# A change to a kernel

A Trainium2 kernel in raw Bass. Each change is traced through the code before it is run; then its result is given, and at the end why.

## The inputs

From the reference program:

~~~python
D_MODEL = 1024
BATCH = 1
SEQ = 2048
DEPTH = 2
N_MIXERS = 2
N_ATTN_LAYERS = (DEPTH + 1) // 2
N_REC_LAYERS = DEPTH // 2
HEAD_DIM = 64
N_HEADS = D_MODEL // HEAD_DIM
N_KV_HEADS = 2
GROUP = N_HEADS // N_KV_HEADS
ATTN_WIDTH = N_HEADS * HEAD_DIM
KV_WIDTH = N_KV_HEADS * HEAD_DIM
ATTN_IN = 2 * ATTN_WIDTH + 2 * KV_WIDTH
WINDOW = 128
ATTN_BLOCK = 128
ROPE_THETA = 500000.0
ROPE_DIM = HEAD_DIM // 4
REC_HEADS = 8
REC_KEY_DIM = 128
REC_VALUE_DIM = D_MODEL // REC_HEADS
FORGET_DIM = REC_HEADS * REC_KEY_DIM
REC_WIDTH = REC_HEADS * REC_VALUE_DIM
REC_IN = 2 * FORGET_DIM + 2 * REC_WIDTH
REC_CHUNK = 32
NORM_EPS = 1e-6
DEPTH_2 = 1
D_MIX = D_MODEL
GLA_HEADS = 4
GLA_DK = 64
GLA_DV = 128
GLA_KW = GLA_HEADS * GLA_DK
GLA_VW = GLA_HEADS * GLA_DV
GLA_GATE_RANK = 16
GLA_TAU = 16.0
GLA_CHUNK = 64
RWKV_HEAD = 64
RWKV_W = D_MIX - GLA_VW
RWKV_HEADS = RWKV_W // RWKV_HEAD
RWKV_DECAY_RANK = 64
RWKV_A_RANK = 64
RWKV_GN_EPS = 64e-5
GLA_IN = sum(GLA_SPLITS)
def setup_inputs(seed=0):
    out = dict(first_inputs(seed))
    for name, value in second_inputs(seed + 1).items():
        if name != "x":
            out[name + "_2"] = value
    return out
def setup_inputs(seed=0):
    import zlib
    import numpy as np
    out = dict(_drawn_inputs(seed))
    spreads = {}
    factors = {'attn_sinks': 5.612,
     'rec_gnorm_w': 3.957,
     'gla_gate_bias_2': 4.971,
     'gla_norm_w_2': 4.459,
     'rwkv_w_up_2': 4.257,
     'rwkv_a0_2': 6.77,
     'rwkv_k_k_2': 4.081,
     'rwkv_k_a_2': 3.382,
     'rwkv_ln_w_2': 4.76,
     'rwkv_ln_b_2': 22.312}
    for name, (base, spread) in spreads.items():
        noise = np.random.default_rng([zlib.crc32(name.encode()), seed]).standard_normal(out[name].shape)
        drawn = base * np.exp(spread * noise) if base else spread * noise
        out[name] = __import__('jax').numpy.asarray(drawn.astype(out[name].dtype))
    for name, factor in factors.items():
        out[name] = (out[name] * factor).astype(out[name].dtype)
    return out
~~~

## The kernel

This version passes the check below. Parts that the changes do not touch are left out, as marked.

~~~python
from contextlib import ExitStack
import numpy as np
import concourse.bass as bass
from concourse import mybir
F32 = mybir.dt.float32
F32R = mybir.dt.float32r
I32 = mybir.dt.int32
I8 = mybir.dt.int8
ACT = mybir.ActivationFunctionType
ALU = mybir.AluOpType
AX = mybir.AxisListType
P = 128
T = 2048
D = 1024
NT = T // P
KC = D // P
# ... lines 17 to 33 left out
GLA_Q, GLA_K, GLA_V, GLA_R, GLA_Z = 0, 256, 512, 1024, 1040
# ... lines 35 to 58 left out
def constant_tables():
# ... lines 60 to 71 left out
    phases = {
        "common": {"ident": (s == t), "head_ones": (s // HD == t // HD), "ones": np.ones((P, P))},
        "attention": {"band": np.concatenate([np.where(t > s, 0.0, NEG), np.where(t <= s, 0.0, NEG)], 1),
                      "freq": np.tile(inv.astype(np.float32)[None, :], (P, NT))},
# ... lines 76 to 103 left out
    def did(self, name):
        assert self.names[(self.n - self.base) % len(self.names)] == name, (name, self.names)
        self.n += 1
        return self.sem, self.each
    def by(self, name, unit=0):
        assert unit >= 0, (name, unit)
        return self.sem, self.each * (self.base + unit * len(self.names) + self.names.index(name) + 1)
    def end(self):
        return self.sem, self.each * self.n
class Banks:
    def __init__(self, aps):
        self.aps, self.order, self.place = aps, [], {}
    def take(self, *what):
        i = len(self.order)
        self.order.append(what)
        self.place[what] = self.aps[i % len(self.aps)]
        before = self.order[i - len(self.aps)] if i >= len(self.aps) else None
        return self.place[what], before
    def at(self, *what):
        return self.place[what]
def merge(*streams):
    live = [[gen, 0, count] for gen, count in streams if gen is not None]
    while live:
# ... lines 127 to 141 left out
def act(e, out, a, f, bias=0.0, scale=1.0, accum=None):
    if accum is None:
        return e.activation(out, a, f, bias=bias, scale=scale)
    return e.activation(out, a, f, bias=bias, scale=scale, accum_out=accum)
def product(pe, out, a, b, start, stop):
    pe.matmul(out, a[0], b[0], start=start, stop=False)
    pe.matmul(out, a[0], b[1], start=False, stop=False)
    return pe.matmul(out, a[1], b[0], start=False, stop=stop)
class Core:
    def __init__(self, nc, ctx, ins, spans, at):
        self.nc, self.ctx, self.ins, self.table = nc, ctx, ins, None
        self.pe, self.act, self.dve, self.pool, self.sp = nc.tensor, nc.scalar, nc.vector, nc.gpsimd, nc.sync
        self.every, self.stores, self.known = [], [], {}
        self.bank = [ctx.enter_context(nc.psum_tensor(f"bank{i}", [P, 512], F32))[:, :] for i in range(8)]
# ... lines 156 to 158 left out
        self.hT, self.hT_cut = whole("hT"), self.second_name("hT_cut", KC * T, at_byte, KC)
        at_byte = nc.sbuf_base
        self.oT, self.oT_cut = whole("oT"), self.second_name("oT_cut", KC * T, at_byte, KC)
# ... lines 162 to 231 left out
def turn_rows(k, S, banks, h, tile, half, taken):
    pe = k.pe
    b, before = banks.take(f"h{half}", tile)
    if before is not None:
        pe.wait_ge(*taken(*before))
    for j in range(4):
        c = 4 * half + j
        ins = pe.transpose(b[:, j * P:(j + 1) * P], h[:, c * P:(c + 1) * P], k.c("ident"))
    ins.then_inc(*S["pe"].did(f"t{half}"))
def keep_rows(k, S, banks, nw, tile, half):
    v = k.dve
    v.wait_ge(*S["pe"].by(f"t{half}", tile))
    v.tensor_tensor(k.hT[:, 4 * half:4 * half + 4, tile * P:(tile + 1) * P],
                    banks.at(f"h{half}", tile).rearrange("p (c t) -> p c t", c=4),
                    bc(nw[:, 4 * half:4 * half + 4], 2, P), ALU.mult).then_inc(*S["hT"].did(f"h{half}"))
def attention(k):
# ... lines 248 to 253 left out
    nw, st = k.room(KC), k.room(8)
    b_row, sinks = k.room(QKV), k.room(NH)
    cs, sn = k.room(NT * RH), k.room(NT * RH)
    pos_i = k.oT[:, 6, T // 2:T // 2 + NT].bitcast(I32)
# ... lines 258 to 269 left out
    banks = Banks(k.bank)
    U = 4 * NT
    N = norm_steps(k)
    x_got = [k.loads(f"x{i}_loaded") for i in range(2)]
    b_got, s_got, p_got, t_got = (k.loads(n) for n in ("b_row_loaded", "sinks_loaded", "positions_loaded", "table_loaded"))
    w_got = [k.loads(f"wq{c}_loaded") for c in range(KC)]
# ... lines 276 to 288 left out
    def taken(kind, n):
        at = {"h0": (N["hT"], "h0"), "h1": (N["hT"], "h1"), "g0": (Qv, "b0"), "g1": (Qv, "b1"), "g2": (Qv, "b2"),
# ... lines 291 to 298 left out
    def in_turn(norm, turn, qkv, divide, values, scores):
        for t in range(3):
            norm(t)
        run(qkv(0))
        ahead = None
        for u in range(-2, U + 1):
            step = (u + 2) % 4
            if step == 0:
                ahead = qkv((u + 2) // 4 + 1) if (u + 2) // 4 + 1 < NT else None
            if u + 5 <= NT:
                norm(u + 5)
            if 0 <= u < U:
                turn(u)
            if ahead is not None and step < 3:
                next(ahead)
                next(ahead)
            if -1 <= u < U - 1:
                divide(u + 1)
            if u >= 1:
                values(u - 1)
            if u + 2 < U:
                scores(u + 2)
            if ahead is not None:
                for _ in range((2, 2, 3)[step] if step < 3 else 9):
                    next(ahead, None)
    def no_turn(u):
        pass
    def on_sp():
        def load_x(t):
            if t >= 2:
                sp.wait_ge(*N["dve"].by("scaled", t - 2))
            sp.dma_start(x_at[t % 2], x_in[t * P:(t + 1) * P, :]).then_inc(*x_got[t % 2].did("in"))
        for t in range(2):
            load_x(t)
# ... lines 333 to 337 left out
        for c in range(KC):
            sp.dma_start(wq[:, c], w_in[c * P:(c + 1) * P, 0:QKV]).then_inc(*w_got[c].did("in"))
        for t in range(2, NT):
            load_x(t)
    def on_pe():
        def norm(t):
            if t >= 1:
                pe.wait_ge(*N["dve"].by("scaled", t - 1))
                for half in range(2):
                    turn_rows(k, N, banks, h_at[(t - 1) % 2], t - 1, half, taken)
        def qkv(t):
            for i, (c0, n) in enumerate(((0, 512), (512, 512), (1024, 256))):
                b, before = banks.take(f"g{i}", t)
                if i == 0:
                    pe.wait_ge(*N["hT"].by("h1", t))
                if before is not None:
                    pe.wait_ge(*taken(*before))
                for c in range(KC):
                    if t == 0 and i == 0:
                        pe.wait_ge(*w_got[c].by("in"))
# ... lines 358 to 364 left out
            for half in range(2):
                b, before = banks.take(f"q{half}", t)
                if half == 0:
                    pe.wait_ge(*Qv.by("turned", t))
                if before is not None:
                    pe.wait_ge(*taken(*before))
# ... lines 371 to 374 left out
            b, before = banks.take("k", t)
            pe.wait_ge(*Qv.by("dup", t))
            if before is not None:
                pe.wait_ge(*taken(*before))
# ... lines 379 to 382 left out
        def scores(u):
            t, g, quad, lo = view(u)
# ... lines 385 to 387 left out
            for par in range(2):
                b, before = banks.take(f"s{par}", u)
                if before is not None:
                    pe.wait_ge(*taken(*before))
                pair.append(b)
            for j in range(2):
                for par in range(2):
                    blk = 4 * g + 2 * quad + j
                    rows = slice(64 * par, 64 * par + 64)
                    ins = pe.matmul(pair[par][:, j * 256 + lo:(j + 1) * 256], qT[rows, blk * P:(blk + 1) * P],
                                    k_pair[t % 2][rows, g, lo // P:2, :], start=True, stop=True)
            ins.then_inc(*s_pe.did("s"))
        def turn(u):
            t = u // 4
            pe.wait_ge(*d_v.by("p", u))
            for s in range(0 if t else 1, 2):
                b, before = banks.take(f"t{s}", u)
                if before is not None:
                    pe.wait_ge(*taken(*before))
# ... lines 407 to 409 left out
        def values(u):
            t, g, quad, _ = view(u)
            first = 0 if t else 1
            b, before = banks.take("o", u)
            pe.wait_ge(*t1_a.by("t", u))
            if before is not None:
                pe.wait_ge(*taken(*before))
            pair = probT4(u).rearrange("p s (j r) q -> p s r j q", r=2)
            for par in range(2):
                for s in range(first, 2):
                    ins = pe.matmul(b[64 * par:64 * par + 64, 0:2 * P], v_keep[:, (t - 1 + s) % 3, g * HD:(g + 1) * HD],
                                    pair[:, s, par, :, :], start=(s == first), stop=(s == 1))
            ins.then_inc(*o_pe.did("o"))
        in_turn(norm, turn, qkv, no_turn, values, scores)
    def on_act():
        def rope():
            for i, out in enumerate((sn, cs)):
                a.wait_ge(*rope_v.by(f"r4{i}"))
                act(a, out, k.oT[:, 7, 3 * NT * RH:4 * NT * RH], ACT.Sin).then_inc(*rope_a.did(("sin", "cos")[i]))
        def norm(t):
            if t < NT:
                a.wait_ge(*x_got[t % 2].by("in", t // 2))
                if t >= 2:
                    a.wait_ge(*N["pe"].by("t1", t - 2))
                act(a, h_at[t % 2], x_at[t % 2], ACT.Square,
                    accum=st[:, 4 * (t % 2):4 * (t % 2) + 1]).then_inc(*N["act"].did("sq"))
        def qkv(t):
# ... lines 437 to 441 left out
            act(a, v_keep[:, t % 3, :], x_tile[:, V0:V0 + P], ACT.Copy).then_inc(*Qa.did("v"))
            yield
            for half in range(2):
# ... lines 445 to 447 left out
                act(a, qT[:, half * 512:(half + 1) * 512], banks.at(f"q{half}", t), ACT.Copy).then_inc(*Qa.did(f"q{half}"))
            kv = banks.at("k", t)[:, 0:2 * P].rearrange("p (g t) -> p g t", g=2)
            a.wait_ge(*Qpe.by("k", t))
            act(a, k_pair[t % 2][:, :, 1, :], kv, ACT.Copy)
            act(a, k_pair[(t + 1) % 2][:, :, 0, :], kv, ACT.Copy).then_inc(*Qa.did("k"))
            yield
        def scores(u):
            mx, ng, rs, se, dn, rc = stats(u)
            lo = view(u)[3]
            a.wait_ge(*s_v.by("ng", u))
            for h in range(QUAD):
                e = act(a, prob4(u)[:, h, lo:], prob4(u)[:, h, lo:], ACT.Exp, bias=ng[:, h:h + 1], accum=rs[:, h:h + 1])
# ... lines 460 to 462 left out
        def turn(u):
            for s in range(0 if u >= 4 else 1, 2):
# ... lines 465 to 470 left out
                act(a, probT4(u)[:, s], banks.at(f"t{s}", u).rearrange("p (h q) -> p h q", h=QUAD),
                    ACT.Copy).then_inc(*(t1_a if s else t0_a).did("t"))
        rope()
        in_turn(norm, turn, qkv, no_turn, no_turn, scores)
    def on_pool():
        for t in range(NT):
            s0 = 4 * (t % 2)
            pool.wait_ge(*N["dve"].by("mean", t))
            pool.tensor_tensor(st[:, s0 + 2:s0 + 3], st[:, s0 + 1:s0 + 2], k.eps_col(-0.5), ALU.pow).then_inc(*N["pool"].did("root"))
    def on_dve():
        def rope():
            n = NT * RH
            pos, ang, turn, red = (k.oT[:, 7, i * n:(i + 1) * n] for i in range(4))
            v.wait_ge(*p_got.by("in"))
            v.tensor_copy(pos[:, 0:NT], pos_i).then_inc(*rope_v.did("pos"))
            v.wait_ge(*t_got.by("in"))
            v.wait_ge(*rope_v.by("pos"))
            v.tensor_tensor(ang.rearrange("p (n f) -> p n f", f=RH), freq.rearrange("p (n f) -> p n f", f=RH),
                            bc(pos[:, 0:NT], 2, RH), ALU.mult).then_inc(*rope_v.did("ang"))
            two_pi = 2.0 * np.pi
            hi = float(np.float32(6.28125))
            mid = float(np.round((two_pi - hi) * 2.0 ** 20) / 2.0 ** 20)
            low = float(two_pi - hi - mid)
            magic = float(1.5 * 2.0 ** 23)
            most = float(np.float32(np.pi) - np.float32(1e-6))
            for i, quarter in enumerate((0.0, 0.25)):
# ... lines 497 to 503 left out
                stt(v, red, turn, -hi, ang, ALU.mult, ALU.add).then_inc(*rope_v.did(f"r0{i}"))
# ... lines 505 to 512 left out
        def norm(t):
            s0 = 4 * (t % 2)
            if t < NT:
                v.wait_ge(*N["act"].by("sq", t))
                ts(v, st[:, s0 + 1:s0 + 2], st[:, s0:s0 + 1], 1.0 / D, ALU.mult, EPS, ALU.add).then_inc(*N["dve"].did("mean"))
                v.wait_ge(*N["pool"].by("root", t))
                ts(v, h_at[t % 2], x_at[t % 2], st[:, s0 + 2:s0 + 3], ALU.mult).then_inc(*N["dve"].did("scaled"))
            if t >= 1:
                for half in range(2):
                    keep_rows(k, N, banks, nw, t - 1, half)
        def qkv(t):
            for i, (c0, n) in enumerate(((0, 512), (512, 512), (1024, 256))):
# ... lines 525 to 530 left out
                v.tensor_tensor(x_tile[:, c0:c0 + n], banks.at(f"g{i}", t)[:, 0:n], b_row[:, c0:c0 + n],
# ... lines 532 to 551 left out
        def divide(u):
            mx, ng, rs, se, dn, rc = stats(u)
            lo = view(u)[3]
# ... lines 555 to 559 left out
            for h in range(QUAD):
                d = ts(v, prob4(u)[:, h, lo:], prob4(u)[:, h, lo:], rc[:, h:h + 1], ALU.mult, 0.5, ALU.mult)
            d.then_inc(*d_v.did("p"))
        def values(u):
# ... lines 564 to 566 left out
            v.tensor_copy(k.oT[:, blk:blk + 2, t * P:(t + 1) * P],
                          banks.at("o", u)[:, 0:2 * P].rearrange("p (j q) -> p j q", j=2)).then_inc(*o_v.did("o"))
        def scores(u):
            t, g, quad, lo = view(u)
# ... lines 571 to 575 left out
            for par in range(2):
                for j in range(2):
                    h = 2 * j + par
                    m = v.tensor_tensor_reduce(
                        out=prob4(u)[:, h, lo:], in0=banks.at(f"s{par}", u)[:, j * 256 + lo:(j + 1) * 256],
                        in1=band[:, lo:], scale=HD ** -0.5, scalar=sinks[:, h0 + h:h0 + h + 1],
# ... lines 582 to 586 left out
        v.tensor_copy(nw, k.cols("pre0")).then_inc(*nw_ok.did("set"))
# ... lines 588 to 592 left out
        in_turn(norm, no_turn, qkv, divide, values, scores)
# ... lines 594 to 598 left out
def attention_gate(k):
# ... lines 600 to 608 left out
    bank = lambda n: k.bank[n % 8]
    cols = lambda g: slice(g * G, (g + 1) * G)
    w_got = [k.loads(f"wz{i}_loaded") for i in range(2)]
    w_a, w_p = k.steps("wz_rounded", "hi"), k.steps("wz_rest", "lo")
    h_a, h_v = k.steps("h_rounded", "hi"), k.steps("h_rest", "lo")
    z_pe, z_a = k.steps("z_products", "z"), k.steps("z_tanh", "th")
    b_v, z_v = k.steps("z_bias", "set", "half"), k.steps("z_gated", "u", "o")
    def in_turn(columns, cut, unit):
        columns(0)
        for f in range(KC):
            for g in range(NG):
                if f == 0:
                    cut(g)
                if g == 1 and f + 1 < KC:
                    columns(f + 1)
                unit(f, g, f * NG + g)
    def nothing(*_):
        pass
    def on_sp():
        def columns(f):
            if f >= 2:
                sp.wait_ge(*z_pe.by("z", (f - 1) * NG - 1))
            sp.dma_start(raw[f % 2], k.columns_of(w_in, Z0 + f * P, P)).then_inc(*w_got[f % 2].did("in"))
        in_turn(columns, nothing, nothing)
    def on_pe():
        def unit(f, g, n):
            if g == 0:
                pe.wait_ge(*w_p.by("lo", f))
            if n >= 8:
                pe.wait_ge(*z_v.by("u", n - 8))
            for c in range(KC):
                if f == 0:
                    pe.wait_ge(*h_v.by("lo", g * KC + c))
                ins = product(pe, bank(n), (w_hi[f % 2][:, c, :], w_lo[f % 2][:, c, :]),
                              (h_hi[:, c, cols(g)], k.hT_cut[:, c, cols(g)]), start=(c == 0), stop=(c == KC - 1))
            ins.then_inc(*z_pe.did("z"))
        in_turn(nothing, nothing, unit)
    def on_act():
        def columns(f):
            a.wait_ge(*w_got[f % 2].by("in", f // 2))
            act(a, w_hi[f % 2], raw[f % 2], ACT.Copy).then_inc(*w_a.did("hi"))
        def cut(g):
            for c in range(KC):
                act(a, h_hi[:, c, cols(g)], k.hT[:, c, cols(g)], ACT.Copy).then_inc(*h_a.did("hi"))
        def unit(f, g, n):
            if n == 0:
                a.wait_ge(*b_v.by("half"))
            a.wait_ge(*z_pe.by("z", n))
            if n >= 2:
                a.wait_ge(*z_v.by("o", n - 2))
            k.tanh(th[n % 2], bank(n), bias=hb[:, f:f + 1], scale=0.5).then_inc(*z_a.did("th"))
        in_turn(columns, cut, unit)
    def on_pool():
        def columns(f):
            pool.wait_ge(*w_a.by("hi", f))
            pool.tensor_tensor(w_lo[f % 2], raw[f % 2], w_hi[f % 2], ALU.subtract).then_inc(*w_p.did("lo"))
        in_turn(columns, nothing, nothing)
    def on_dve():
        def cut(g):
            for c in range(KC):
                v.wait_ge(*h_a.by("hi", g * KC + c))
                v.tensor_tensor(k.hT_cut[:, c, cols(g)], k.hT[:, c, cols(g)], h_hi[:, c, cols(g)],
                                ALU.subtract).then_inc(*h_v.did("lo"))
        def unit(f, g, n):
            o = k.oT[:, f, cols(g)]
            v.wait_ge(*z_a.by("th", n))
            stt(v, ub[n % 2], bank(n), zb[:, f:f + 1], o, ALU.add, ALU.mult).then_inc(*z_v.did("u"))
            v.wait_ge(*z_v.by("u", n))
            stt(v, o, th[n % 2], 1.0, ub[n % 2], ALU.add, ALU.mult).then_inc(*z_v.did("o"))
        v.tensor_copy(zb, k.cols("att_zb")).then_inc(*b_v.did("set"))
        v.wait_ge(*b_v.by("set"))
        ts(v, hb, zb, 0.5, ALU.mult).then_inc(*b_v.did("half"))
        in_turn(nothing, cut, unit)
    on_sp()
    on_pe()
    on_act()
    on_pool()
    on_dve()
def finish_layer(k, x_in, x_out, w_out, bias, post_w, next_w, last_w):
    k.phase()
    pe, a, v, pool, sp = k.pe, k.act, k.dve, k.pool, k.sp
    (wo, wo_lo), (_, wo_hi) = ([x.rearrange("p (c n) -> p c n", c=KC) for x in k.room_cut(KC * D)] for _ in range(2))
    rows = [(name, k.room(D), src) for name, src in (("b", bias), ("p", post_w), ("l", last_w)) if src is not None]
    row = {name: at for name, at, _ in rows}
# ... lines 693 to 699 stand in the diff
    stored = [k.loads(f"x{i}_stored") for i in range(2)]
    for s in stored:
        if s not in k.stores:
            k.stores.append(s)
    w_a, w_v = k.steps("wo_rounded", "hi"), k.steps("wo_rest", "lo")
    c_a, c_p = k.steps("o_rounded", "hi"), k.steps("o_rest", "lo")
    nw_ok = k.steps("norm_weights", "set")
    m_pe = k.steps("out_products", "m0", "m1")
    squares = ("sq0", "sq1") if post_w is not None else ("sq1",)
    y_names = ("y0", "y1")
    if bias is not None:
        y_v, y_a = k.steps("out_biased", *y_names), None
    else:
        y_v, y_a = None, k.steps("out_copied", *y_names)
    y_ok = y_v or y_a
    s_a = k.steps("out_squares", *squares)
    s_p = k.steps("out_root", *(f"root{q[2]}" for q in squares))
    s_v = k.steps("out_scaled", *(("mean0", "post") if post_w is not None else ()), "new", "mean1", "o")
    N = {"pe": k.steps("norm_turned", "t0", "t1"), "hT": k.steps("hT_written", "h0", "h1")}
    def taken(kind, n):
# ... lines 720 to 744 stand in the diff
                sp.dma_start(x_out[t * P:(t + 1) * P, :], junk).then_inc(*stored[t % 2].did("in"))
# ... lines 746 to 757 stand in the diff
                if n == 0:
                    pe.wait_ge(*c_p.by("lo", t))
# ... lines 760 to 767 stand in the diff
                ins.then_inc(*m_pe.did(f"m{n}"))
        def rest(t):
# ... lines 770 to 777 stand in the diff
        def rest(t):
            s0, y, x = 8 * (t % 2), y_at[t % 2], x_at[t % 2]
            if y_a is not None:
                for n in range(2):
                    a.wait_ge(*m_pe.by(f"m{n}", t))
                    if t >= 2 and n == 0:
                        a.wait_ge(*s_p.by("root1", t - 2))
                    act(a, y[:, n * 512:(n + 1) * 512], banks.at(f"m{n}", t), ACT.Copy).then_inc(*y_a.did(f"y{n}"))
            if post_w is not None:
                a.wait_ge(*y_ok.by("y1", t))
                if t >= 1:
                    a.wait_ge(*N["pe"].by("t1", t - 1))
# ... lines 790 to 799 stand in the diff
            pool.tensor_tensor(part(k.oT_cut, t), part(k.oT, t), part(k.hT_cut, t), ALU.subtract).then_inc(*c_p.did("lo"))
        def root(t, which):
            s0 = 8 * (t % 2) + 4 * which
            pool.wait_ge(*s_v.by(f"mean{which}", t))
            pool.tensor_tensor(st[:, s0 + 2:s0 + 3], st[:, s0 + 1:s0 + 2], k.eps_col(-0.5),
                               ALU.pow).then_inc(*s_p.did(f"root{which}"))
        def rest(t):
# ... lines 807 to 813 stand in the diff
            v.wait_ge(*s_a.by(f"sq{which}", t))
            ts(v, st[:, s0 + 1:s0 + 2], st[:, s0:s0 + 1], 1.0 / D, ALU.mult, EPS, ALU.add).then_inc(*s_v.did(f"mean{which}"))
        def rest(t):
            s0, y, x = 8 * (t % 2), y_at[t % 2], x_at[t % 2]
            if y_v is not None:
                for n in range(2):
                    v.wait_ge(*m_pe.by(f"m{n}", t))
                    if t >= 2 and n == 0:
                        v.wait_ge(*s_p.by("root1", t - 2))
                    v.tensor_tensor(y[:, n * 512:(n + 1) * 512], banks.at(f"m{n}", t), row["b"][:, n * 512:(n + 1) * 512],
                                    ALU.add).then_inc(*y_v.did(f"y{n}"))
            if post_w is not None:
                mean(t, 0)
                v.wait_ge(*s_p.by("root0", t))
                stt(v, y, y, st[:, s0 + 2:s0 + 3], row["p"], ALU.mult, ALU.mult).then_inc(*s_v.did("post"))
                v.wait_ge(*s_v.by("post", t))
            else:
                v.wait_ge(*y_ok.by("y1", t))
            v.wait_ge(*x_got[t % 2].by("in", t // 2))
            v.tensor_tensor(x, x, y, ALU.add).then_inc(*s_v.did("new"))
            mean(t, 1)
            v.wait_ge(*s_p.by("root1", t))
            if last_w is not None:
                if t >= 1:
                    v.wait_ge(*stored[(t - 1) % 2].by("in", (t - 1) // 2))
                stt(v, junk, x, st[:, s0 + 6:s0 + 7], row["l"], ALU.mult, ALU.mult).then_inc(*s_v.did("o"))
                return
            if t >= 1 and post_w is None:
# ... lines 842 to 848 stand in the diff
        if next_w is not None:
# ... lines 850 to 856 stand in the diff
    on_pool()
    on_dve()
def recurrence(k):
    k.phase()
    nc, pe, a, v, pool, sp = k.nc, k.pe, k.act, k.dve, k.pool, k.sp
    w_in = k.ins["rec_w_in"][0]
    heads = D // RK
    w_at = [k.room_cut(2 * KC * RK) for _ in range(4)]
    raw = [x[0].rearrange("p (s c n) -> p s c n", s=2, c=KC)[:, 0] for x in w_at]
    w_lo, w_hi = ([x[1].rearrange("p (s c n) -> p s c n", s=2, c=KC)[:, s] for x in w_at] for s in range(2))
    q_at, k_at, b_at, z_at, v_at, th_at = (k.rooms(2, G) for _ in range(6))
    tf_at, lg_at = k.room(G), k.room(G)
    d_at, e_at = k.rooms(3, G), k.rooms(3, G)
    sc_at, eb_at, qt_at, kt_at, e0_at = (k.room(G) for _ in range(5))
    state = k.rooms(5, RK)
    o, w = k.spans["recurrence"]
    k.tables["recurrence"] = k.room(w)
    width = LEVELS * G // 2
    sel = k.room(width // 4).bitcast(I8)
    kept = k.room(heads * RK)
    lb = k.room(8 * KC)
    l0, l1, lm, bb, ab, nb = (lb[:, i * KC:(i + 1) * KC] for i in range(6))
    gn = k.room(1)
    fb, kb = Banks(k.bank[0:4]), Banks(k.bank[4:8])
    visits = [(half, h) for half in range(2) for h in range(heads)]
    UN = 2 * len(visits)
    unit = lambda u: (visits[u // 2][1], 2 * visits[u // 2][0] + u % 2)
    hi_of = lambda g: (k.oT_cut if g < NG // 2 else k.hT_cut)[:, :, ((g + NG // 2) % NG) * G:((g + NG // 2) % NG + 1) * G]
    cols = lambda g: slice(g * G, (g + 1) * G)
    view = lambda ap, H: ap.rearrange("p (n a i) -> p n a i", a=2, i=H)
    v4 = lambda ap: split_of(ap, 4)
    w_got = [k.loads(f"wr{i}_loaded") for i in range(4)]
    t_got, sel_got = k.loads("table_loaded"), k.loads("select_loaded")
    w_a = [k.steps(f"wr{i}_rounded", "hi") for i in range(4)]
    w_p = [k.steps(f"wr{i}_rest", "lo") for i in range(4)]
    h_a, h_v = k.steps("h_rounded", "hi"), k.steps("h_rest", "lo")
    set_v = k.steps("bounds_prepared", "sel", "lb0", "lb1", "gn", "half", "max", "x0", "x1", "sum", "rc", "share", "bb", "nb", "least", "ab")
    set_a = k.steps("bounds_exp", "l0", "l1")
    Fpe = k.steps("front_products", "q", "z", "f", "v", "vt")
    Fa = k.steps("front_scalar", "thq", "thz", "thf", "lg", "v", "dx", "vt")
    Fv = k.steps("front_vector", "q", "z", "k", "b", "e1", "e2")
    Fp = k.steps("front_pool", "d")
    Bpe = k.steps("back_products", "diag", *(f"l{l}" for l in range(LEVELS)), "kt", "ds", "o", "norm")
    Ba = k.steps("back_scalar", *(f"dx{l}" for l in range(1, 6)), "dx6", "eb", "dk", "sq", "ln", "rs")
    Bv = k.steps("back_vector", "e1_1", "e2_1", "diag", *(x for l in range(5) for x in (f"e1_{l + 2}", f"e2_{l + 2}", f"s{l}")),
                 "qt", "dk", "s5", "s6", "kt", "st0", "st1", "st2", "st3", "on", "out")
    Bp = k.steps("back_pool", *(f"d{l}" for l in range(1, 7)), "dk")
    def taken_front(kind, u):
        at = {"q": (Fv, "q"), "z": (Fv, "z"), "f": (Fa, "thf"), "v": (Fa, "v"), "vt": (Fa, "vt")}
        s, name = at[kind]
        return s.by(name, u)
    def taken_back(kind, u):
        at = {"diag": (Bv, "diag"), "kt": (Bv, "kt"), "ds": (Bv, "st3"), "o": (Bv, "on"), "norm": (Ba, "ln")}
        s, name = at[kind] if kind in at else (Bv, kind)
        return s.by(name, u)
    def in_turn(front, back):
        run(front(0))
        for u in range(UN):
            merge((front(u + 1) if u + 1 < UN else None, 36), (back(u), 23))
    def piece_due(u, after):
        i = {"q": 2, "z": 0, "f": 3, "v": 1}[after]
        visit = u // 2 + (1 if after != "q" else 0)
        due = u % 2 == 0 and visit >= 1 if after == "q" else u % 2 == 1 and visit < len(visits)
        return (i, visit) if due else (None, None)
    th = lambda u, i: th_at[(3 * u + i) % 2]
    d_of = lambda u, i: d_at[(8 * u + i) % 3]
    e_of = lambda u, i: e_at[(7 * u + i) % 3]
    def on_sp():
        def load(i, visit):
            if visit:
                pe_name = {0: "q", 3: "z", 1: "f", 2: "v"}[i]
                sp.wait_ge(*Fpe.by(pe_name, 2 * visit - 1))
            h = visits[visit][1]
            sp.dma_start(raw[i], k.columns_of(w_in, i * D + h * RK, RK)).then_inc(*w_got[i].did("in"))
        sp.dma_start(k.tables["recurrence"], k.ins["table"][:, o:o + w]).then_inc(*t_got.did("in"))
        sp.dma_start(k.oT[:, 0, 0:width], k.ins["select"]).then_inc(*sel_got.did("in"))
# ... lines 933 to 935 left out
    def on_pe():
        def project(i, name, u):
            h, g = unit(u)
            b, before = fb.take(name, u)
            if u % 2 == 0:
                pe.wait_ge(*w_p[i].by("lo", u // 2))
            if before is not None:
                pe.wait_ge(*taken_front(*before))
            for c in range(KC):
                if h == 0 and i == 0:
                    pe.wait_ge(*h_v.by("lo", g * KC + c))
                ins = product(pe, b, (w_hi[i][:, c, :], w_lo[i][:, c, :]), (hi_of(g)[:, c, :], k.hT_cut[:, c, cols(g)]),
# ... lines 948 to 951 left out
        def front(u):
# ... lines 953 to 961 left out
            b, before = fb.take("vt", u)
# ... lines 963 to 970 left out
        def back(u):
# ... lines 972 to 974 left out
            b, before = kb.take("diag", u)
# ... lines 976 to 983 left out
            for l in range(LEVELS):
# ... lines 985 to 988 left out
                b, before = kb.take(f"s{l}", u)
# ... lines 990 to 1001 left out
            b, before = kb.take("kt", u)
# ... lines 1003 to 1011 left out
            b, before = kb.take("ds", u)
# ... lines 1013 to 1021 left out
            b, before = kb.take("o", u)
# ... lines 1023 to 1038 left out
            b, before = kb.take("norm", u)
# ... lines 1040 to 1045 left out
        in_turn(front, back)
# ... lines 1047 to 1064 left out
    def on_act():
        def split(i, visit):
            if i is not None:
                a.wait_ge(*w_got[i].by("in", visit))
                act(a, w_hi[i], raw[i], ACT.Copy).then_inc(*w_a[i].did("hi"))
# ... lines 1070 to 1073 left out
        def front(u):
            h, g = unit(u)
            if h == 0:
# ... lines 1077 to 1080 left out
                for c in range(KC):
                    act(a, hi_of(g)[:, c, :], k.hT[:, c, cols(g)], ACT.Copy).then_inc(*h_a.did("hi"))
# ... lines 1083 to 1107 left out
            act(a, th(u, 2), fb.at("v", u), ACT.Copy).then_inc(*Fa.did("v"))
# ... lines 1109 to 1112 left out
            act(a, v_at[u % 2], fb.at("vt", u), ACT.Copy).then_inc(*Fa.did("vt"))
# ... lines 1114 to 1151 left out
        in_turn(front, back)
    def on_pool():
        def split(i, visit):
            if i is not None:
                pool.wait_ge(*w_a[i].by("hi", visit))
                pool.tensor_tensor(w_lo[i], raw[i], w_hi[i], ALU.subtract).then_inc(*w_p[i].did("lo"))
# ... lines 1158 to 1210 left out
        in_turn(front, back)
    def on_dve():
        def front(u):
            h, g = unit(u)
            q, kk, b, z = q_at[u % 2], k_at[u % 2], b_at[u % 2], z_at[u % 2]
            if h == 0:
                for c in range(KC):
                    v.wait_ge(*h_a.by("hi", g * KC + c))
                    v.tensor_tensor(k.hT_cut[:, c, cols(g)], k.hT[:, c, cols(g)], hi_of(g)[:, c, :],
                                    ALU.subtract).then_inc(*h_v.did("lo"))
# ... lines 1221 to 1237 left out
        def halves(u, l, e, d, s, first, second):
            H = 1 << l
            e4, d4 = view(e, H), view(d, H)
            v.tensor_tensor(e4[:, :, 0, :], d4[:, :, 0, :], view(k_at[u % 2], H)[:, :, 0, :], ALU.mult).then_inc(*s.did(first))
# ... lines 1242 to 1317 left out
        in_turn(front, back)
# ... lines 1319 to 1324 left out
def gla(k):
# ... lines 1326 to 1328 left out
    fb, kb = Banks(k.bank[0:3]), Banks(k.bank[3:8])
# ... lines 1330 to 1332 left out
    first = {"q": GLA_Q, "k": GLA_K, "v": GLA_V, "z": GLA_Z}
# ... lines 1334 to 1352 left out
    w_got = {name: k.loads(f"gla_{name}_loaded") for name in wide}
# ... lines 1354 to 1373 left out
    def in_turn(front, back):
        run(front(0))
        for u in range(UN):
            merge((front(u + 1) if u + 1 < UN else None, 19), (back(u), 14))
    def on_sp():
        def piece(p, name):
# ... lines 1380 to 1383 left out
            sp.dma_start(w_at[name], k.columns_of(w_in, first[name] + p * n, n)).then_inc(*w_got[name].did("in"))
# ... lines 1385 to 1390 left out
    def on_pe():
# ... lines 1392 to 1397 left out
        def bank(kind, u):
            b, before = fb.take(kind, u)
# ... lines 1400 to 1402 left out
        def back_bank(kind, u):
            b, before = kb.take(kind, u)
# ... lines 1405 to 1407 left out
        def lows():
            pe.wait_ge(*g_got[0].by("in"))
            for g in range(NG):
                b = bank("low", g)
                gen = project(b, wg, 0, g, m=16)
                while True:
                    try:
                        next(gen)
                    except StopIteration as done:
                        done.value.then_inc(*l_pe.did("low"))
                        break
        def front(u):
            p, g = units[u]
            for h in range(2):
                b = bank(f"z{h}", u)
                if g == 0 and h == 0:
                    pe.wait_ge(*w_got["z"].by("in", p))
# ... lines 1425 to 1427 left out
            b = bank("g", u)
# ... lines 1429 to 1433 left out
            for name in "qk":
                b = bank(name, u)
                if g == 0:
                    pe.wait_ge(*w_got[name].by("in", p))
                ins = yield from project(b, w_at[name], 0, g)
                ins.then_inc(*Fpe.did(name))
            if g == 0:
                pe.wait_ge(*w_got["v"].by("in", p))
            for half in range(2):
                b = bank(f"v{half}", u)
# ... lines 1444 to 1501 left out
        in_turn(front, back)
    def on_act():
        def front(u):
# ... lines 1505 to 1529 left out
            for half in range(2):
# ... lines 1531 to 1533 left out
                act(a, vvv(u)[:, 2 * half:2 * half + 2, :], fb.at(f"v{half}", u).rearrange("p (u n) -> p u n", u=2),
                    ACT.Copy).then_inc(*Fa.did(f"v{half}"))
            yield
        def back(u):
            a.wait_ge(*Bpe.by("kt", u))
            act(a, kt_at, kb.at("kt", u), ACT.Copy).then_inc(*Ba.did("kt"))
# ... lines 1540 to 1555 left out
        for g in range(NG):
            a.wait_ge(*l_pe.by("low", g))
            act(a, low[0:16, g * G:(g + 1) * G], fb.at("low", g)[0:16, :], ACT.Copy).then_inc(*l_a.did("low"))
        in_turn(front, back)
# ... lines 1560 to 1563 left out
    def on_dve():
# ... lines 1565 to 1627 left out
        in_turn(front, back)
# ... lines 1629 to 1633 left out
def delta_rule(k):
    k.phase()
    nc, pe, a, v, pool, sp = k.nc, k.pe, k.act, k.dve, k.pool, k.sp
    fb, sb, vb, cb = (Banks(k.bank[2 * i:2 * i + 2]) for i in range(4))
# ... lines 1638 to 1664 left out
    half = lambda i: slice(64 * i, 64 * i + 64)
# ... lines 1666 to 1672 left out
    w_got = [k.loads(f"wd{i}_loaded") for i in range(4)]
# ... lines 1674 to 1694 left out
    def taken(kind, u):
# ... lines 1696 to 1703 left out
    def in_turn(carry, solve, scores, factors, front):
        for i in range(UN + 4):
            at = lambda stream, back: stream(i - back) if 0 <= i - back < UN else None
            merge((at(carry, 4), 5), (at(solve, 3), 10), (at(scores, 2), 7), (at(factors, 1), 6), (at(front, 0), 22))
# ... lines 1708 to 1719 left out
    def on_sp():
# ... lines 1721 to 1724 left out
        for p in range(4):
# ... lines 1726 to 1729 left out
            for i, c0 in enumerate((RW_R, RW_K, RW_V, RW_Z)):
                sp.dma_start(wv[:, i], k.columns_of(w_in, c0 + p * P, P)).then_inc(*w_got[i].did("in"))
    def on_pe():
        mm = pe.matmul
        def bank(ring, kind, u):
            b, before = ring.take(kind, u)
            if before is not None:
                pe.wait_ge(*taken(*before))
# ... lines 1738 to 1744 left out
        def gates():
            pe.wait_ge(*first_got.by("in"))
            for g in range(NG):
                b = bank(fb, "w", g)
# ... lines 1749 to 1751 left out
        def front(u):
            p, g = groups[u]
            cs = slice(g * GD, (g + 1) * GD)
            for i, name in enumerate(("w0", "a0")):
                b = bank(fb, name, u)
# ... lines 1757 to 1764 left out
            for i, name in ((3, "z"), (0, "r"), (1, "k"), (2, "v")):
                b = bank(fb, name, u)
                if g == 0:
                    pe.wait_ge(*w_got[i].by("in", p))
# ... lines 1769 to 1774 left out
        def factors(u):
            yield
            yield
            b = bank(cb, "ss", u)
# ... lines 1779 to 1783 left out
            b = bank(cb, "bn", u)
# ... lines 1785 to 1787 left out
        def halve(l, u, ring, s, came, t1, vec):
            b = bank(ring, f"l{l}a", u)
# ... lines 1790 to 1794 left out
            b = bank(ring, f"l{l}b", u)
# ... lines 1796 to 1803 left out
        def scores(u):
            beta, kappa = beta_at[u % 2], kappa_at[u % 2]
            b = bank(sb, "tr", u)
# ... lines 1807 to 1811 left out
            b2 = [bank(sb, f"m{h}", u) for h in range(2)]
# ... lines 1813 to 1817 left out
            b2 = [bank(sb, f"x{h}", u) for h in "ab"]
# ... lines 1819 to 1824 left out
        def solve(u):
            beta_tm, kappa_tm, v_tm = (tm_at[u % 2][:, i * P:(i + 1) * P] for i in range(3))
            rh3, wu3 = by_h(rh_at[u % 2]), by_h(wu_at)
            b = bank(vb, "lk", u)
# ... lines 1829 to 1836 left out
            b = bank(vb, "wu", u)
# ... lines 1838 to 1843 left out
            b2 = [bank(vb, f"gu{c}", u) for c in range(2)]
# ... lines 1845 to 1852 left out
            b = bank(vb, "ry", u)
# ... lines 1854 to 1859 left out
        def carry(u):
            p, g = groups[u]
            for c in range(2):
                b = bank(cb, f"c{c}", u)
# ... lines 1864 to 1872 left out
            b = bank(cb, "y", u)
# ... lines 1874 to 1880 left out
            b = bank(cb, "mean", u)
# ... lines 1882 to 1884 left out
            b = bank(cb, "var", u)
# ... lines 1886 to 1889 left out
        in_turn(carry, solve, scores, factors, front)
    def on_act():
        def before(kind, first, n):
            s = shift[kind]
            if first:
                return act(a, s[:, 0:1], cols[:, 0:1], ACT.Copy, scale=0.0)
            return act(a, s[:, 0:1], s[:, n:n + 1], ACT.Copy)
        def shifted(kind, b, j, n):
            return act(a, shift[kind][:, 1:n + 1], b[:, 0:n], ACT.Identity, scale=col("mu", j))
        def front(u):
            p, g = groups[u]
            for name, slot, done in (("w0", 0, "gl"), ("a0", 1, "av")):
                a.wait_ge(*Fpe.by(name, u))
                if u:
                    a.wait_ge(*Fv.by(done, u - 1))
# ... lines 1905 to 1944 left out
        def scores(u):
            b = sb.at("tr", u)
            a.wait_ge(*Spe.by("tr", u))
            act(a, by_h(rh_at[u % 2])[:, :, 0:64], by_h(b[:, 0:P]), ACT.Copy).then_inc(*Sa.did("a"))
            act(a, tm_at[u % 2], b[:, P:4 * P], ACT.Copy).then_inc(*Sa.did("tm"))
            for _ in range(7):
                yield
        def solve(u):
            a.wait_ge(*Vpe.by("lk", u))
            act(a, by_h(rh_at[u % 2])[:, :, 64:128], by_h(vb.at("lk", u)[:, 0:P]), ACT.Copy).then_inc(*Va.did("lk"))
# ... lines 1955 to 1957 left out
            act(a, wu_at, vb.at("wu", u)[:, 0:2 * P], ACT.Copy).then_inc(*Va.did("wu"))
# ... lines 1959 to 1961 left out
            act(a, yi_at[u % 2], vb.at("ry", u)[:, P:2 * P], ACT.Copy).then_inc(*Va.did("yi"))
# ... lines 1963 to 1986 left out
        in_turn(carry, solve, scores, factors, front)
# ... lines 1988 to 1993 left out
    def on_dve():
# ... lines 1995 to 2127 left out
        in_turn(carry, solve, scores, factors, front)
# ... lines 2129 to 2154 left out
def kernel(**inputs):
# ... lines 2156 to 2159 left out
    arrays, ins = {}, {}
# ... lines 2161 to 2163 left out
        ins[name] = nc.dram_tensor(f"in_{name}", a.shape, mybir.dt.from_np(a.dtype), kind="ExternalInput").ap()
    positions = np.ascontiguousarray(np.asarray(inputs["positions"]).reshape(NT, P).T)
# ... lines 2166 to 2168 left out
        ins[name] = nc.dram_tensor(name, a.shape, mybir.dt.from_np(a.dtype), kind="ExternalInput").ap()
# ... lines 2170 to 2175 left out
~~~

## The check

Each version is built for the chip and then run in the instruction-level simulator with its race detector on. The run must end, and the outputs must be finite and agree with the reference within bounds. A version can fail by a data race, a semaphore race, a deadlock, NaN or inf, wrong values, a read of memory that it has not written, or a refusal by the build. The simulator fills memory that was never written with NaN and refuses most reads of bytes that still belong to an earlier tile.

## Change 1, to the kernel above

~~~diff
--- before.py
+++ after.py
@@ -693,7 +693,7 @@
     nw = k.room(KC) if next_w is not None else None
     x_at, y_at, junk, st = k.rooms(2, D), k.rooms(2, D), k.room(D), k.room(16)
     part = lambda ap, t: ap[:, :, t * P:(t + 1) * P]
-    banks = Banks(k.bank)
+    banks, hbanks = Banks(k.bank[0:6]), Banks(k.bank[6:8])
     w_got = [k.loads(f"wo{c}_loaded") for c in range(KC)]
     r_got = k.loads("rows_loaded")
     x_got = [k.loads(f"x{i}_loaded") for i in range(2)]
@@ -720,25 +720,32 @@
         if kind[0] == "m":
             return y_ok.by("y" + kind[1], n)
         return N["hT"].by(kind, n)
-    def in_turn(cut, first, rest):
-        cut(0)
-        cut(1)
-        for t in range(NT):
-            if t + 2 < NT:
-                cut(t + 2)
+    AT_ONCE = 3
+    def in_turn(cut, begin, first, rest):
+        for t in range(AT_ONCE):
+            cut(t)
+        begin()
+        done = 0
+        for t in range(AT_ONCE, NT):
+            cut(t)
             first(t)
-            if t:
-                rest(t - 1)
-        rest(NT - 1)
-    def nothing(t):
+            while done < (t - 1 if t > AT_ONCE else 1):
+                rest(done)
+                done += 1
+        for t in range(done, NT):
+            rest(t)
+    def nothing(t=None):
         pass
     def on_sp():
-        def first(t):
+        def load_x(t):
             if t >= 2:
                 sp.wait_ge(*s_v.by("o", t - 2))
                 if last_w is None:
                     sp.wait_ge(*stored[t % 2].by("in", t // 2 - 1))
             sp.dma_start(x_at[t % 2], x_in[t * P:(t + 1) * P, :]).then_inc(*x_got[t % 2].did("in"))
+        def begin():
+            load_x(0)
+            load_x(1)
         def rest(t):
             if last_w is not None:
                 sp.wait_ge(*s_v.by("o", t))
@@ -746,12 +753,27 @@
             else:
                 sp.wait_ge(*s_v.by("new", t))
                 sp.dma_start(x_out[t * P:(t + 1) * P, :], x_at[t % 2]).then_inc(*stored[t % 2].did("in"))
+            if t + 2 < NT:
+                load_x(t + 2)
         for c in range(KC):
             sp.dma_start(wo[:, c, :], w_out[c * P:(c + 1) * P, :]).then_inc(*w_got[c].did("in"))
         for name, at, src in rows:
             sp.dma_start(at, src.unsqueeze(0).broadcast_to([P, D])).then_inc(*r_got.did("in"))
-        in_turn(nothing, first, rest)
+        in_turn(nothing, begin, nothing, rest)
     def on_pe():
+        def begin():
+            held = [[banks.take(f"m{n}", t)[0] for n in range(2)] for t in range(AT_ONCE)]
+            for c in range(KC):
+                pe.wait_ge(*w_v.by("lo", c))
+                for t in range(AT_ONCE):
+                    if c == 0:
+                        pe.wait_ge(*c_p.by("lo", t))
+                    for n in range(2):
+                        ins = product(pe, held[t][n], (part(k.hT_cut, t)[:, c, :], part(k.oT_cut, t)[:, c, :]),
+                                      (wo_hi[:, c, n * 512:(n + 1) * 512], wo_lo[:, c, n * 512:(n + 1) * 512]),
+                                      start=(c == 0), stop=(c == KC - 1))
+                        if c == KC - 1:
+                            ins.then_inc(*m_pe.did(f"m{n}"))
         def first(t):
             for n in range(2):
                 b, before = banks.take(f"m{n}", t)
@@ -760,8 +782,6 @@
                 if before is not None:
                     pe.wait_ge(*taken(*before))
                 for c in range(KC):
-                    if t == 0 and n == 0:
-                        pe.wait_ge(*w_v.by("lo", c))
                     ins = product(pe, b, (part(k.hT_cut, t)[:, c, :], part(k.oT_cut, t)[:, c, :]),
                                   (wo_hi[:, c, n * 512:(n + 1) * 512], wo_lo[:, c, n * 512:(n + 1) * 512]),
                                   start=(c == 0), stop=(c == KC - 1))
@@ -770,8 +790,8 @@
             if last_w is None:
                 pe.wait_ge(*s_v.by("o", t))
                 for half in range(2):
-                    turn_rows(k, N, banks, junk, t, half, taken)
-        in_turn(nothing, first, rest)
+                    turn_rows(k, N, hbanks, junk, t, half, taken)
+        in_turn(nothing, begin, first, rest)
     def on_act():
         def cut(t):
             act(a, part(k.hT_cut, t), part(k.oT, t), ACT.Copy).then_inc(*c_a.did("hi"))
@@ -790,10 +810,11 @@
                 act(a, junk, y, ACT.Square, accum=st[:, s0:s0 + 1]).then_inc(*s_a.did("sq0"))
             a.wait_ge(*s_v.by("new", t))
             act(a, y, x, ACT.Square, accum=st[:, s0 + 4:s0 + 5]).then_inc(*s_a.did("sq1"))
-        for c in range(KC):
-            a.wait_ge(*w_got[c].by("in"))
-            act(a, wo_hi[:, c, :], wo[:, c, :], ACT.Copy).then_inc(*w_a.did("hi"))
-        in_turn(cut, nothing, rest)
+        def begin():
+            for c in range(KC):
+                a.wait_ge(*w_got[c].by("in"))
+                act(a, wo_hi[:, c, :], wo[:, c, :], ACT.Copy).then_inc(*w_a.did("hi"))
+        in_turn(cut, begin, nothing, rest)
     def on_pool():
         def cut(t):
             pool.wait_ge(*c_a.by("hi", t))
@@ -807,7 +828,7 @@
             if post_w is not None:
                 root(t, 0)
             root(t, 1)
-        in_turn(cut, nothing, rest)
+        in_turn(cut, nothing, nothing, rest)
     def on_dve():
         def mean(t, which):
             s0 = 8 * (t % 2) + 4 * which
@@ -842,7 +863,7 @@
                 v.wait_ge(*N["pe"].by("t1", t - 1))
             ts(v, junk, x, st[:, s0 + 6:s0 + 7], ALU.mult).then_inc(*s_v.did("o"))
             for half in range(2):
-                keep_rows(k, N, banks, nw, t, half)
+                keep_rows(k, N, hbanks, nw, t, half)
         for c in range(KC):
             v.wait_ge(*w_a.by("hi", c))
             v.tensor_tensor(wo_lo[:, c, :], wo[:, c, :], wo_hi[:, c, :], ALU.subtract).then_inc(*w_v.did("lo"))
@@ -850,7 +871,7 @@
             v.tensor_copy(nw, k.cols(next_w)).then_inc(*nw_ok.did("set"))
             v.wait_ge(*nw_ok.by("set"))
         v.wait_ge(*r_got.end())
-        in_turn(nothing, nothing, rest)
+        in_turn(nothing, nothing, nothing, rest)
     on_sp()
     on_pe()
     on_act()
~~~

### Trace

1. Hunks in order.
- Hunk 1: `banks` shrinks to banks 0-5, and a new `hbanks` holds banks 6-7.
- Hunk 2: `in_turn` gains `begin`, starts with three cuts, and runs `rest` by a counter `done`. `nothing` takes an optional argument. On SP, `first` becomes `load_x`, and `begin` loads x tiles 0 and 1.
- Hunk 3: SP `rest` issues `load_x(t + 2)`. PE gains `begin`, which runs tiles 0-2 with c outermost over six banks.
- Hunk 4: `first` loses its wait on `w_v`.
- Hunk 5: `turn_rows` takes `hbanks`.
- Hunk 6: the ACT `wo_hi` copies move into `begin`, after cuts 0-2.
- Hunks 7-9: Pool and DVE pass the extra argument, and `keep_rows` reads `hbanks`.

2. The loop by hand. cut(0), cut(1), cut(2), begin.
- t=3: bound 1, so cut(3), first(3), rest(0).
- t=4: bound 3, so cut(4), first(4), rest(1), rest(2).
- t=5: bound 4, so cut(5), first(5), rest(3).
- A middle trip, t=9, runs rest(7). t=15 runs rest(13). The tail runs rest(14) and rest(15).

Every cut, first (3-15) and rest runs once. Products 0-2 are in `begin`, so all 16 tiles are covered.

3. Do the call shapes match? SP passes (nothing, begin, nothing, rest), PE (nothing, begin, first, rest), ACT (cut, begin, nothing, rest), Pool (cut, nothing, nothing, rest), DVE (nothing, nothing, nothing, rest). `begin()` has no argument, and `def nothing(t=None)` accepts that.

4. Bank ring. `held` takes m0,0 / m1,0 / m0,1 / m1,1 / m0,2 / m1,2 into banks 0-5. There are six takes from six APs, so every `before` is None and dropping it by `[0]` loses nothing. first(3) takes index 6 into bank 0 with before ("m0",0), and `taken` gives `y_ok.by("y0", 0)`. first(4) waits on y of tile 1 and first(15) on y of tile 12. Each reuse therefore waits for the reader of the bank three tiles back.

5. Six groups open at once: can one `start` clear another's bits? The Trainium skill says that a first matmul clears the written bits of its whole 2 KiB bank on the quadrants it writes, and only that bank. `held[t][n]` is a different bank for each group. At c=0 each gets `start=True` once, in the first of the three matmuls of `product`. Later products add, and `stop` comes at c=7. Order of addition within a bank is the same as before.

6. Step names. `did` asserts the order m0, m1. At c=7 the loop does t=0 n=0, n=1, then t=1, and so on: m0, m1, m0, m1, m0, m1. `by("m1", 2)` is the sixth count. The increments sit on the matmuls themselves, and the skill states that matmuls complete in program order, so the count means what it says.

7. Operands of `begin`: who writes them? `part(k.hT_cut, t)` comes from ACT cut(t) and `part(k.oT_cut, t)` from Pool cut(t), which waits `c_a.by("hi", t)`. PE waits `c_p.by("lo", t)` at c=0 before each tile's first product. `wo_hi` and `wo_lo` chunk c: DVE waits `w_a.by("hi", c)` and then increments `w_v`, and PE waits `w_v.by("lo", c)` at every c. By the end of `begin` all eight have been waited for, so the line removed from `first` is covered by PE's own earlier waits.

8. Could `keep_rows(t)` write hT over an operand still being read? hT and hT_cut share bytes. DVE writes tile 0 after its rest(0), which begins at m_pe (directly or through y_a). m1 of tile 0 counts only at c=7, after all reads of tile 0 for n=0 and n=1. Pool's read of hT_cut is behind c_p, which PE waited on. cut(t) touches only tile t's columns, and the rest running near it is at tile t-1 or below.

9. Turn banks. `turn_rows` on `hbanks`: h0,0 goes to bank 6 and h1,0 to bank 7. h0,1 goes to bank 6 again, before ("h0",0), waiting `N["hT"].by("h0", 0)`. DVE increments that on the `tensor_tensor` which reads the bank. `keep_rows` finds the AP through `hbanks.at`, and `on_pe()` is called before `on_dve()`, so the place exists. ACT and DVE read products through `banks.at("m..")`, which is still in `banks`. A PE write and a DVE read of one bank are thus never unordered.

10. SP order. Old: load 0, load 1, rest 0, load 2, rest 1, load 3. New: begin gives load 0, load 1; rest(0), load 2; rest(1), load 3; and so on to rest(13), load 15, rest(14), rest(15). The sequence is identical, behind the same wo and rows loads. `load_x(2)` still waits `s_v.by("o", 0)` and, when it applies, `stored[0].by("in", 0)`, which the store just issued will meet.

11. Deadlock at the start. ACT runs cuts 0-2, which need no wait in the printed line, then the wo chunks on `w_got`. Pool follows the cuts. DVE's wo_lo loop needs only w_a, then `r_got`. PE `begin` can therefore finish. first(3) needs c_p 3 and y(0). On ACT, cut(3) comes before rest(0), and on Pool cut(3) comes before root(0). y(0) needs m_pe only.

12. Does the double trip at t=4 close a cycle? PE: first(3), rest(0), first(4), rest(1), rest(2), first(5). first(4) needs y(1). DVE reaches it after `keep_rows(0)`, which needs PE rest(0), already earlier on PE. ACT in rest(1) waits t1(0), also earlier. PE rest(2) needs o(2): product 2 came in `begin`, x(2) was loaded after SP rest(0), and root1(0) is done. The wait for t1(1) is met by PE rest(1). first(5) needs c_p 5, and ACT and Pool reach cut(5) after their rest(2), which needs nothing of first(5).

In general, PE rest(t-2) comes after first(t), so its products are issued. first(t) needs y(t-3), whose DVE turn needs transposes of t-4; PE did rest(t-3) before first(t). The tail rest(14), rest(15) uses products 14 and 15, already issued. No cycle was found.

13. Buffers of depth two and one. PE running further ahead affects only PSUM. y is rewritten at t after `root1` of t-2, as before. `junk` is guarded by `N["pe"].by("t1", t - 1)` or by `stored`. x is guarded in `load_x`. The order of rest on DVE, ACT and Pool is unchanged, so these guards keep their meaning. In the `last_w` case PE `rest` does nothing and first(t) still waits y(t-3).

14. Unseen: `k.phase()` and the code of `steps`. The change adds no room, and its new names are bank slices. Operands of `begin` are the same slices as in `first`, so widths stay at 128 columns of weights and 512 outputs, one bank.

15. Weighing. No fault was found in values, order or progress. The riskiest new access is PE's reuse of bank 0 in first(3) after the grouped `begin`; `pe.wait_ge(*taken(*before))` with ("m0",0) closes it. Next comes the c-outermost accumulation, closed by the separate bank for each group. The forecast is that this version passes.

Verdict before the run: it passes the check (chance of passing: 93 in 100).

### Result

The version passed the check. It also gave the right result on a Trainium2 chip.

## Why change 1 passed

A near version deadlocked:

~~~text
DeadlockException: Deadlock detected!
simulate(): machine quiescent with 39 timeline(s) still parked — deadlock:
  core 0 I-6628: parked on SemWait { wait: SyncWait { sync_type: semaphore, id: 167, ant_name: Some("out_scaled"), wait_mode: sem_ge_imm, wait_value: Some(8), wait_reg: None }, receive_overhead_ns: 0 }
  core 0 I-6953: parked on SemWait { wait: SyncWait { sync_type: semaphore, id: 164, ant_name: Some("out_biased"), wait_mode: sem_ge_imm, wait_value: Some(3), wait_reg: None }, receive_overhead_ns: 29 }
[cut]
~~~

From that version to this one:

~~~diff
--- before.py
+++ after.py
@@ -694,5 +694,5 @@
     x_at, y_at, junk, st = k.rooms(2, D), k.rooms(2, D), k.room(D), k.room(16)
     part = lambda ap, t: ap[:, :, t * P:(t + 1) * P]
-    banks = Banks(k.bank)
+    banks, hbanks = Banks(k.bank[0:6]), Banks(k.bank[6:8])
     w_got = [k.loads(f"wo{c}_loaded") for c in range(KC)]
     r_got = k.loads("rows_loaded")
@@ -721,5 +721,5 @@
             return y_ok.by("y" + kind[1], n)
         return N["hT"].by(kind, n)
-    AT_ONCE = 4
+    AT_ONCE = 3
     def in_turn(cut, begin, first, rest):
         for t in range(AT_ONCE):
@@ -730,5 +730,5 @@
             cut(t)
             first(t)
-            while done < min(2 * (t - AT_ONCE + 1), t - 1):
+            while done < (t - 1 if t > AT_ONCE else 1):
                 rest(done)
                 done += 1
@@ -791,5 +791,5 @@
                 pe.wait_ge(*s_v.by("o", t))
                 for half in range(2):
-                    turn_rows(k, N, banks, junk, t, half, taken)
+                    turn_rows(k, N, hbanks, junk, t, half, taken)
         in_turn(nothing, begin, first, rest)
     def on_act():
@@ -864,5 +864,5 @@
             ts(v, junk, x, st[:, s0 + 6:s0 + 7], ALU.mult).then_inc(*s_v.did("o"))
             for half in range(2):
-                keep_rows(k, N, banks, nw, t, half)
+                keep_rows(k, N, hbanks, nw, t, half)
         for c in range(KC):
             v.wait_ge(*w_a.by("hi", c))
~~~

The weak place is PE's `rest(0)`: its transposes need PSUM banks whose previous readers must not themselves depend on those transposes.

In the near version `AT_ONCE = 4` fills all eight banks with tiles 0-3, and `first(4)` takes banks 0 and 1 again. With the shared ring, h0 of tile 0 gets bank 2, last holding m0 of tile 1, so PE waits for y0 of tile 1. On DVE that step comes after `keep_rows` of tile 0, which waits for those very transposes. PE and DVE wait on each other. The message's `out_biased` wait of 3 fits: y0 of tile 1 is 1·2+0+1 = 3, on the bias path. The `out_scaled` wait of 8 is likely a consequence.

Here `Banks(k.bank[6:8])` gives tile 0's transposes empty banks, and later ones wait only for `keep_rows` of the preceding tile. Product banks wait for y of t-3, and the transposes of t-4 precede `first(t)` on PE. Before the change one ring of eight worked because tile 0's transposes took banks 4 and 5, unused until then.

The deciding rule comes from the code: each engine's instructions wait in its program order. The accumulation rests on the PSUM page: a `start` clears the written bits of its whole bank on the quadrants it writes, and here each open group has a bank of its own.

The trace in hindsight. Steps 9 and 12 decided it: the transposes get banks of their own, and the wait of `first(t)` on y reaches back only to transposes already issued on PE. Step 5 closed the other risk, groups held open together.

Step 12 is false in "PE did rest(t-3) before first(t)": at t=4 only `rest(0)`, which is t-4, has been issued, and at t=3 none has. The conclusion stands, since y of t-3 needs only the transposes of t-4, and the step's own trip list had the right order.

The result settles step 14's doubt about the unprinted `k.phase()` and `steps` for this version, in the simulator and on the chip.

To carry over. When a change holds more accumulation banks open and shares their ring with a later stage, check that the previous reader of each reused bank does not come, on its own engine, after a step that needs output of that later stage which is not yet issued ahead of the wait for that reader.
